# A change to a kernel

A Trainium2 kernel in Tile. Each change is traced through the code before it is run; then its result is given, and at the end why.

## The inputs

From the reference program:

~~~python
D_MODEL = 1024
BATCH = 1
SEQ = 256
DEPTH = 1
MIX_WIDTH = D_MODEL
GMLP_WIDTH = MIX_WIDTH // 2
RWKV_WIDTH = MIX_WIDTH - GMLP_WIDTH
HEAD_DIM = 64
GMLP_HEADS = GMLP_WIDTH // HEAD_DIM
RWKV_HEADS = RWKV_WIDTH // HEAD_DIM
CHUNK = 128
DECAY_LORA = 32
ICLR_LORA = 32
GATE_LORA = 96
RWKV_PROJ = 3 * RWKV_WIDTH + DECAY_LORA + ICLR_LORA + GATE_LORA
IN_WIDTH = 2 * GMLP_WIDTH + RWKV_PROJ
N_GROUPS = 4
EXPERTS_PER_GROUP = 8
N_EXPERTS = N_GROUPS * EXPERTS_PER_GROUP
TOP_K = 2
EXPERT_HIDDEN = 512
MOE_BLOCK = 128
RMS_EPS = 1e-6
LN_EPS = 1e-5
GN_EPS = 64e-5
DEPTH_2 = 2
N_HEADS = 16
HEAD_DIM_2 = D_MODEL // N_HEADS
D_FF = ((8 * D_MODEL // 3 + 127) // 128) * 128
CONV_WIDTH = 3
Q_BLOCK = 128
N_MIXERS = 2
N_MOD = 6
N_SB_LAYERS = (DEPTH_2 + 1) // 2
N_FOX_LAYERS = DEPTH_2 // 2
_drawn_inputs = setup_inputs
def setup_inputs(seed=0):
    out = dict(first_inputs(seed))
    for name, value in second_inputs(seed + 1).items():
        if name != "x":
            out[name + "_2"] = value
    return out
def setup_inputs(seed=0):
    import zlib
    import numpy as np
    out = dict(_drawn_inputs(seed))
    spreads = {}
    factors = {'ada_b': 3.933,
     'norm1_g': 2.835,
     'gmlp_ln_w': 6.356,
     'gmlp_ln_b': 8.0,
     'gmlp_bs': 2.789,
     'rwkv_w2': 5.931,
     'rwkv_k_k': 39.128,
     'rwkv_k_a': 4.669,
     'rwkv_gn_w': 6.802,
     'rwkv_gn_b': 47.864,
     'norm2_g': 3.02,
     'router_group_b': 8.0,
     'router_expert_b': 8.0,
     'g_mix_post_2': 2.745,
     'g_ffn_post_2': 2.895,
     'b_conv_2': 7.998}
    for name, (base, spread) in spreads.items():
        noise = np.random.default_rng([zlib.crc32(name.encode()), seed]).standard_normal(out[name].shape)
        drawn = base * np.exp(spread * noise) if base else spread * noise
        out[name] = __import__('jax').numpy.asarray(drawn.astype(out[name].dtype))
    for name, factor in factors.items():
        out[name] = (out[name] * factor).astype(out[name].dtype)
    return out
~~~

## The kernel

This version passes the check below. Parts that the changes do not touch are left out, as marked.

~~~python
import math
from contextlib import ExitStack
from functools import partial
from itertools import accumulate, chain, count
import numpy as np
import concourse.bass as bass
import concourse.tile as tile
from concourse import mybir
F32 = mybir.dt.float32
F32R = mybir.dt.float32r
BF16 = mybir.dt.bfloat16
I32 = mybir.dt.int32
AF = mybir.ActivationFunctionType
OP = mybir.AluOpType
PSUM = bass.MemoryType.PSUM
AX = mybir.AxisListType
D = 1024
S = 256
KT = 8
HD = 64
EPS = 1e-6
BIG = 6
MORE = 2
GROUPS = (range(0, 10), range(10, 16))
EARLY = {4: "em", 3: "ay", 11: "oo", 17: "xg"}
ORDER = (0, 1, 2, 5, 6, 7, 8, 9, 10, 3, 4, 11, 12, 13, 14, 15, 16, 17)
FILL_A = (0, 0, 2, 8, 0, 2)
FILL_P = (0, 4, 2)
FILL_E = 3
FILL = (((1, 1, 1, 1, 1, 2, 1, 0), 2, (1, 2, 1, 1, 1, 1, 1, 0) + (1,) * 10 + (0,) * 4, 3),
        ((0, 0, 0, 0, 1, 1, 0, 0), 2, (1,) * 4 + (0,) * 18, 0))
ENDV = (1, 2, 3, 4, 6, 7)
ENDO = (0, 2, 3, 7)
PREF = 2
PREL = 2
PREV = 3
ONACT = (1, 2, 3)
_E = mybir.EngineType
MAN = {_E.Activation, _E.DVE}
_N = dict(c=8, n1g=8, c2=8, bias=144, mu=14, a0=4, k_k=4, k_a=4, gn_w=4, gn_b=4, r_k=4, n2g=8, fng=8, mpre=16, fpre=16,
          mpost=16, fpost=16, gbs=8, b_fg=1, conv=176)
COLS = dict(zip(_N, accumulate(_N.values(), initial=0)))
NPAR = sum(_N.values())
def bcast_rows(ap, n=128):
    return bass.AP(tensor=ap.tensor, offset=ap.offset, ap=[[0, n]] + [list(x) for x in ap.ap])
def block(ctx, tc, A, out, dbg=None):
    nc = tc.nc
    PE, ACT, DVE, POOL, SP = nc.tensor, nc.scalar, nc.vector, nc.gpsimd, nc.sync
    const = ctx.enter_context(tc.tile_pool(name="const", bufs=1))
    ring = ctx.enter_context(tc.tile_pool(name="ring", bufs=6))
    slots = lambda p: partial(p.tile, tag="w")
    rings = [slots(ring)]
    bigp = ctx.enter_context(tc.tile_pool(name="big", bufs=BIG))
    def big8(name, shape, dt=F32):
        return bigp.tile(shape, dt, name=name, tag="w")
    split = []
    psum = ctx.enter_context(tc.tile_pool(name="psum", bufs=4, space=PSUM))
    def dump(name, ap):
        if dbg is not None:
            dbg(nc, name, ap)
    def pmm():
        return psum.tile([128, 512], F32, tag="mm", name="pmm")
    def pacc():
        return psum.tile([128, 512], F32, tag="acc", name="pacc")
    jp = const.tile([128, 128], F32, name="jp")
    POOL.iota(jp, pattern=[[1, 128]], base=0, channel_multiplier=-1, allow_small_or_imprecise_dtypes=True)
    ident = const.tile([128, 128], F32, name="ident")
    DVE.tensor_scalar(ident, jp, 0.0, None, op0=OP.is_equal)
    gte = const.tile([128, 2, 128], F32, name="gte")
    gt, ge = gte[:, 0, :], gte[:, 1, :]
    DVE.tensor_scalar(gt, jp, 0.0, None, op0=OP.is_gt)
    DVE.tensor_scalar(ge, jp, 0.0, None, op0=OP.is_ge)
    sel = const.tile([128, 1], F32, name="sel")
    DVE.tensor_tensor(sel, ident[:, 0:1], ident[:, 32:33], op=OP.add)
    DVE.tensor_tensor(sel, sel, ident[:, 64:65], op=OP.add)
    DVE.tensor_tensor(sel, sel, ident[:, 96:97], op=OP.add)
    par = const.tile([128, NPAR], F32, name="par")
    SP.dma_start(out=par, in_=A["par"])
    x_sb = const.tile([128, 2, D], F32, name="x_sb")
    for i in range(2):
        SP.dma_start(out=x_sb[:, i, :], in_=A["x"][0, 128 * i:128 * i + 128, :])
    def colr(key, n, o=0):
        return par[:, COLS[key] + o:COLS[key] + o + n]
    def col(key, i):
        return colr(key, 1, i)
    csil = const.tile([128, 8], F32, name="csil")
    ACT.activation(csil, colr("c2", 8), AF.Silu)
    cvec = [colr("c", 8), csil]
    wfr = const.tile([128, KT, 52], F32, name="wfr")
    wf, rw = wfr[:, :, 0:16], wfr[:, :, 16:52]
    rb = const.tile([128, 36], F32, name="rb")
    io8 = const.tile([128, 8], F32, name="io8")
    POOL.iota(io8, pattern=[[1, 8]], base=0, channel_multiplier=0, allow_small_or_imprecise_dtypes=True)
    slot = const.tile([128, 64], F32, name="slot")
    POOL.iota(slot, pattern=[[1, 64]], base=-1000, channel_multiplier=0, allow_small_or_imprecise_dtypes=True)
    ones = const.tile([128, 128], F32, name="ones")
    POOL.memset(ones, 1.0)
    def staging(shape, name):
        rings.append(rings.pop(0))
        return rings[-1](shape, F32, name=name)
    def load_cols(w, c0, n):
        t = staging([128, 8, 256], "wcols")
        SP.dma_start(out=t[:, :, 0:n], in_=w.rearrange("(k p) c -> p k c", p=128)[:, :, c0:c0 + n])
        return t
    def load_rows(w, r0, n=2):
        t = staging([128, 2, 1024], "wrows")
        SP.dma_start(out=t[:, 0:n, :], in_=w[r0:r0 + 128 * n, :].rearrange("(k p) c -> p k c", p=128))
        return t
    def load_runs(w, k, k0, n):
        t = staging([128, n, w.shape[1]], "wruns")
        SP.dma_start(out=t, in_=w.rearrange("(p k) c -> p k c", k=k)[:, k0:k0 + n, :])
        return t
    gate = []
    def split_w(src, ahead=False):
        sh = list(src.shape)
        n = sh[1] * sh[2]
        if ahead:
            hl = big8("hilo", [128, 2, 1024], F32R)
            hl = [hl[:, 0, :], hl[:, 1, :]]
        else:
            hl = [split[-1].tile([128, 1024], F32R, name="w" + t, tag=t) for t in ("hi", "lo")]
        hi, lo = (t[:, 0:n].rearrange("p (a b) -> p a b", a=sh[1]) for t in hl)
        with ExitStack() as behind:
            for i in gate:
                behind.enter_context(tc.issue_after(i))
            ACT.activation(hi, src, AF.Copy)
            (POOL if ahead else DVE).tensor_tensor(lo, src, hi.bitcast(F32), op=OP.subtract)
        return hi, lo
    gmp = ctx.enter_context(tc.tile_pool(name="gm", bufs=1))
    modc = const.tile([128, 18, 8], F32, name="modc")
    done = set()
    gv = [pmm]
    on_dve = []
    def modulation(w, which, m, r0, each=False):
        j = (r0 // 4) + m
        c = cvec[which]
        groups = lambda a: a.rearrange("p (a g j) -> p g a j", g=4, j=32)
        def products(p, lhsT, rhs, first, last):
            n = rhs.shape[1] // 4
            for g in range(4):
                PE.matmul(p[32 * g:32 * g + 32, 0:n].rearrange("p (a j) -> p a j", j=32), lhsT, groups(rhs)[:, g],
                          start=first, stop=last, skip_group_check=True)
        def columns(src, o):
            n = src.shape[1] // 32
            t = gmp.tile([128, 256], F32, name="gt")[:, 0:32 * n]
            DVE.transpose(out=t, in_=src)
            DVE.tensor_tensor(modc[:, j, o:o + n], t.rearrange("p (a i) -> p a i", i=32)[:, :, 0],
                              colr("bias", n, 8 * j + o), op=OP.add)
        cb = lambda kt: c[:, kt:kt + 1].to_broadcast([128, 32])
        if each:
            for q in range(4):
                wt = load_cols(w, 1024 * m + 256 * q, 256)
                p = pmm()
                for kt in range(KT):
                    products(p, cb(kt), wt[:, kt, :], kt == 0, kt == KT - 1)
# ... lines 156 to 158 left out
        else:
            dve = bool(on_dve)
            acc = on_dve[0].tile([128, 1024], F32, name="gm") if dve else gmp.tile([128, 256], F32, name="ga", bufs=2)
            for q in range(4):
                wt = load_rows(w[:, 1024 * m:1024 * m + 1024], 256 * q)
                if dve:
                    with ExitStack() as behind:
                        for i in gate:
                            behind.enter_context(tc.issue_after(i))
                        for kt in range(2 * q, 2 * q + 2):
                            if kt == 0:
                                DVE.tensor_scalar(acc, wt[:, 0, :], c[:, 0:1], None, op0=OP.mult)
                            else:
                                DVE.scalar_tensor_tensor(acc, wt[:, kt % 2, :], c[:, kt:kt + 1], acc, op0=OP.mult,
                                                         op1=OP.add)
                else:
                    p = gv[-1]()
                    for kt in range(2 * q, 2 * q + 2):
                        products(p, cb(kt), wt[:, kt % 2, :], kt == 2 * q, kt == 2 * q + 1)
                    if q == 0:
                        ACT.activation(acc, p[:, 0:256], AF.Copy)
                    else:
                        DVE.tensor_tensor(acc, p[:, 0:256], acc, op=OP.add)
                if q < 3:
# ... lines 183 to 192 left out
    def fill(n):
        for _ in range(n):
            next(mods, None)
    def need(*js):
        while not done.issuperset(js):
            next(mods)
    nrm = ctx.enter_context(tc.tile_pool(name="nrm", bufs=2))
    def rsqrt(v, name="rsq"):
        n = v.shape[1]
        sh = [v.shape[0], n]
        yt = nrm.tile([128, n], F32, name=name + "y", tag=f"rsy{n}")
        it = nrm.tile([128, n], I32, name=name + "i", tag=f"rsi{n}")
        ht = nrm.tile([128, n], F32, name=name + "h", tag=f"rsh{n}")
        tt = nrm.tile([128, n], F32, name=name + "t", tag=f"rst{n}")
# ... lines 207 to 210 left out
        for _ in range(3):
            if n <= 2:
# ... lines 213 to 215 left out
                for j in range(n):
                    c = slice(j, j + 1)
                    DVE.scalar_tensor_tensor(y[:, c], t[:, c], 1.5, y[:, c], op0=OP.add, op1=OP.mult)
            else:
                DVE.tensor_tensor(t, y, y, op=OP.mult)
                DVE.tensor_tensor(t, t, h, op=OP.mult)
                DVE.scalar_tensor_tensor(y, t, 1.5, y, op0=OP.add, op1=OP.mult)
        return y
    LNEXP = "natural_log_exp_and_others"
    epsc = const.tile([128, 1], F32, name="epsc")
    POOL.memset(epsc, EPS)
    def act_set(name):
        tc.keep_in_program_order(ACT.preload_act_table_set(name))
    def square_sum(src, ss):
        j = nrm.tile([128, D], BF16, name="sqj", bufs=1)[:, 0:src.shape[1]]
        ACT.activation(j, src, AF.Square, accum_out=ss)
    def logs(ss, h, b):
        y = nrm.tile([128, 1], F32, name="rsy", bufs=4)
        ACT.activation(y, ss, AF.Ln, scale=1.0 / D, bias=b)
        ACT.activation(y, y, AF.Exp, scale=-0.5)
        return y, h
    def newton(y, h):
        t, r = (nrm.tile([128, 1], F32, name="rs" + n, bufs=4) for n in "tr")
        DVE.scalar_tensor_tensor(t, y, h, y, op0=OP.mult, op1=OP.mult)
        DVE.scalar_tensor_tensor(r, t, 1.5, y, op0=OP.add, op1=OP.mult)
        return r
    def rstd(ss):
        h = nrm.tile([128, 1], F32, name="rsh", bufs=4)
        DVE.tensor_scalar(h, ss, -0.5 / D, -0.5 * EPS, op0=OP.mult, op1=OP.add)
        return newton(*logs(ss, h, epsc))
    class Rstd:
        def __init__(self):
            self.s = nrm.tile([128, 2], F32, name="ss2", bufs=4)
            self.b, self.hb, self.h = (nrm.tile([128, 1], F32, name="rs" + n, bufs=4) for n in ("b", "hb", "h"))
        def square(self, n, src):
            square_sum(src, self.s[:, n:n + 1])
        def first(self):
            DVE.tensor_scalar(self.b, self.s[:, 0:1], 1.0 / D, EPS, op0=OP.mult, op1=OP.add)
            DVE.tensor_scalar(self.hb, self.s[:, 0:1], -0.5 / D, -0.5 * EPS, op0=OP.mult, op1=OP.add)
        def second(self):
            DVE.scalar_tensor_tensor(self.h, self.s[:, 1:2], -0.5 / D, self.hb, op0=OP.mult, op1=OP.add)
            self.y = logs(self.s[:, 1:2], self.h, self.b)
        def end(self):
            return newton(*self.y)
    def rstd_x(i):
        ss = nrm.tile([128, 1], F32, name="ssx", bufs=4)
        square_sum(x_sb[:, i, :], ss)
        return rstd(ss)
    def norm_T(G, SH, hi, lo):
        dg = [nrm.tile([128, 128], F32, name="dg") for _ in range(2)]
        for i in range(2):
            DVE.tensor_scalar(dg[i], ident, rstd_x(i), None, op0=OP.mult)
        def turn(kt):
            p = pmm()
            for i in range(2):
                PE.matmul(p[:, 128 * i:128 * i + 128], x_sb[:, i, 128 * kt:128 * kt + 128], dg[i], start=i == 0,
                          stop=i == 1, skip_group_check=True)
            ACT.activation(hi[:, kt, :], p[:, 0:256], AF.Identity, scale=G[:, kt:kt + 1], bias=SH[:, kt:kt + 1])
            f = nrm.tile([128, S], F32, name="hf")
            DVE.tensor_scalar(f, p[:, 0:256], G[:, kt:kt + 1], SH[:, kt:kt + 1], op0=OP.mult, op1=OP.add)
            DVE.tensor_tensor(lo[:, kt, :], f, hi[:, kt, :].bitcast(F32), op=OP.subtract)
        return turn
    def flip(src, dg, d, G, SH, hi, lo, banks):
        ps = {}
        def turn(i, *kts):
            for kt in kts:
                p = ps[i, kt] = banks[kt % len(banks)]()[:, 0:128]
                PE.matmul(p, src[:, i, 128 * kt:128 * kt + 128], dg[i], start=True, stop=True)
                h = ACT.activation(hi[:, kt, 128 * i:128 * i + 128], p, AF.Identity, scale=G[:, kt:kt + 1],
                                   bias=SH[:, kt:kt + 1])
            return h
        def rest(i, *kts):
            for kt in kts:
                ts = slice(128 * i, 128 * i + 128)
                p = ps[i, kt]
                f = nrm.tile([128, S], F32, name="hf", bufs=2)[:, 0:128]
                if kt % 2 and i:
                    ACT.activation(f, p, AF.Identity, scale=G[:, kt:kt + 1], bias=SH[:, kt:kt + 1])
                else:
                    DVE.tensor_scalar(f, p, G[:, kt:kt + 1], SH[:, kt:kt + 1], op0=OP.mult, op1=OP.add)
                e = POOL if kt % 2 else DVE
                l = e.tensor_tensor(lo[:, kt, ts], f, hi[:, kt, ts].bitcast(F32), op=OP.subtract)
            return l
        def both(kt):
# ... lines 300 to 304 left out
            f = nrm.tile([128, S], F32, name="hf", bufs=2)
            if kt in ONACT:
                ACT.activation(f, p[:, 0:S], AF.Identity, scale=G[:, kt:kt + 1], bias=SH[:, kt:kt + 1])
            else:
                DVE.tensor_scalar(f, p[:, 0:S], G[:, kt:kt + 1], SH[:, kt:kt + 1], op0=OP.mult, op1=OP.add)
            e = POOL if kt % 2 else DVE
            return h, e.tensor_tensor(lo[:, kt, :], f, hi[:, kt, :].bitcast(F32), op=OP.subtract)
        if len(banks) > 1:
            hl = [both(kt) for kt in range(KT)]
            h, d = hl[7][0], hl[6][1]
        else:
            turn(0, 0), rest(0, 0)
            for kt in range(1, 4):
# ... lines 318 to 326 left out
    def mm3(p, a, b, first, last):
        PE.matmul(p, a[0], b[0], start=first, stop=False, skip_group_check=True)
        PE.matmul(p, a[0], b[1], start=False, stop=False, skip_group_check=True)
        PE.matmul(p, a[1], b[0], start=False, stop=last, skip_group_check=True)
    def rows_ahead(w, n):
        def pieces():
            for k2 in range(4):
                wt = load_rows(w, 256 * k2)
                for a in range(2):
                    yield split_w(wt[:, a:a + 1, :], ahead=2 * k2 + a < n)
        it = pieces()
        return chain([next(it) for _ in range(n)], it)
    def bcast_cols(dst, c):
        for n in range(2):
            p = pmm()
            for a in range(4):
                PE.matmul(p[:, 128 * a:128 * a + 128], c[:, 4 * n + a:4 * n + a + 1].to_broadcast([128, 128]), ident,
                          start=a == 0, stop=a == 3, skip_group_check=True)
            ACT.activation(dst[:, 512 * n:512 * n + 512], p, AF.Copy)
    with ExitStack() as c1:
        pool = c1.enter_context(tc.tile_pool(name="blk1", bufs=1))
        split.append(c1.enter_context(tc.tile_pool(name="split1", bufs=2)))
        act_set(LNEXP)
        G1 = const.tile([128, 8], F32, name="G1")
# ... lines 351 to 353 left out
        def qf(name):
            return pool.tile([128, 1032], F32, name=name, tag="q", bufs=11)
        def qt(name):
            return qf(name)[:, 0:1024].rearrange("p (a b) -> p a b", a=4)
# ... lines 358 to 360 left out
        omu = pool.tile([128, 14], F32, name="omu")
        DVE.tensor_scalar(omu, colr("mu", 14), -1.0, 1.0, op0=OP.mult, op1=OP.add)
        oka = pool.tile([128, 4], F32, name="oka")
        DVE.tensor_scalar(oka, colr("k_a", 4), -1.0, 1.0, op0=OP.mult, op1=OP.add)
        tI = pool.tile([128, 128], I32, name="tI")
        sI = pool.tile([128, 128], I32, name="sI")
        POOL.iota(tI, pattern=[[0, 128]], base=0, channel_multiplier=1)
        POOL.iota(sI, pattern=[[1, 128]], base=0, channel_multiplier=0)
        off = pool.tile([128, 6, 128], F32, name="off")
        offT = pool.tile([128, 128], F32, name="offT")
        mq = pool.tile([128, 128], F32, name="mq")
# ... lines 372 to 381 left out
        EH = math.exp(-0.5)
        cmx = pool.tile([128, 129], F32, name="cmx")
# ... lines 384 to 386 left out
        hsel = pool.tile([128, 4, 8], F32, name="hsel")
        DVE.memset(hsel, 0.0)
        bones = pool.tile([128, 128], F32, name="bones")
# ... lines 390 to 394 left out
        hselT = pool.tile([8, 4, 128], F32, name="hselT")
# ... lines 396 to 403 left out
        def rows(k2):
            for f in first:
                next(f)
            return load_rows(w_in[:, 0:1024], 256 * k2)
        def head(k2):
            for f in first:
                next(f)
            c = slice(2 * k2, 2 * k2 + 2)
            DVE.scalar_tensor_tensor(G1[:, c], modc[:, 1, c], 1.0, colr("n1g", 8)[:, c], op0=OP.add, op1=OP.mult)
            turn(2 * k2), turn(2 * k2 + 1)
        def products(kt, w):
            hi, lo = split_w(w[:, kt % 2:kt % 2 + 1, :])
            for i in range(2):
                ts = slice(128 * i, 128 * i + 128)
                for n in range(2):
                    ns = slice(512 * n, 512 * n + 512)
                    mm3(zp[i][n], (hh[:, kt, ts], hl[:, kt, ts]), (hi[:, 0, ns], lo[:, 0, ns]), kt == 0, kt == 7)
# ... lines 421 to 445 left out
        w2a = pool.tile([128, 512], F32, name="w2a", tag="tmp2", bufs=3)[0:33]
        SP.dma_start(out=w2a[0:32, :], in_=A["rwkv_w2"][0])
        SP.dma_start(out=w2a[32:33, :], in_=A["rwkv_w0"])
        a2t = pool.tile([128, 512], F32, name="a2t", tag="tmp2", bufs=3)[0:64]
        SP.dma_start(out=a2t[32:64, :], in_=A["rwkv_a2"][0])
        g2t = pool.tile([128, 512], F32, name="g2t", tag="tmp2", bufs=3)[0:96]
        SP.dma_start(out=g2t, in_=A["rwkv_g2"][0])
        def proj_T(c0, n, ms, sink):
            wt = load_cols(w_in, c0, n)
            b = 0
            for w in ms:
                hi, lo = split_w(wt[:, :, b:b + w])
                b += w
                p = pmm()
                for kt in range(KT):
                    mm3(p[0:w, 0:S], (hi[:, kt, :], lo[:, kt, :]), (hh[:, kt, :], hl[:, kt, :]),
                        kt == 0, kt == KT - 1)
                sink(p)
        def mix(dst, p, w, mi):
            ACT.activation(dst, p[0:w, 0:S], AF.Copy, scale=omu[0:w, mi:mi + 1])
            DVE.scalar_tensor_tensor(dst[:, 1:S], p[0:w, 0:S - 1], colr("mu", 1, mi)[0:w], dst[:, 1:S],
                                     op0=OP.mult, op1=OP.add)
        zl = pool.tile([64, S], F32, name="zl")
        zg = pool.tile([96, S], F32, name="zg")
        lor = [(zl, 64, 12), (zg, 96, 13)]
        proj_T(2560, 160, [64, 96], lambda p: mix(lor[0][0], p, *lor.pop(0)[1:]))
        def three(dst, c0, mi):
            n = [0]
            def sink(p):
                mix(dst[:, n[0], :], p, 128, mi + n[0])
                n[0] += 1
            for c in range(2):
                proj_T(c0 + 256 * c, 256, [128, 128], sink)
        kT = qt("kT")
        three(kT, 1536, 4)
        twx = pool.tile([33, S], F32, name="twx")
# ... lines 482 to 510 left out
        lsc = pool.tile([128, 4], F32, name="lsc")
# ... lines 512 to 514 left out
        for q in range(4):
            sq = pool.tile([128, S], F32, name="sq", tag="tmp1", bufs=3)
            ACT.activation(sq, kT[:, q, :], AF.Square, scale=col("k_k", q))
            for i in range(2):
                PE.matmul(rn[:, 8 * i:8 * i + 8], sq[:, 128 * i:128 * i + 128], hsel[:, q, :],
                          start=q == 0 and i == 0, stop=q == 3, skip_group_check=True)
        rv = pool.tile([128, 16], F32, name="rv")
        DVE.tensor_scalar(rv, rn[:, 0:16], 1e-24, None, op0=OP.max)
# ... lines 523 to 530 left out
        for i in range(2):
            bst = pool.tile([128, 6], F32, name="bst", bufs=2)
            bag = pool.tile([128, 2], F32, name="bag", bufs=2)
            DVE.bn_stats(bst, vg[:, i, :])
            DVE.bn_aggr(bag, bst)
            lv = pool.tile([128, 1], F32, name="lv", bufs=2)
# ... lines 537 to 552 left out
        rnT = pool.tile([8, S], F32, name="rnT")
# ... lines 554 to 557 left out
        AR = b8("AR").rearrange("p (q c x) t -> p q c x t", q=4, c=2)
        Bt, Kt, km = qt("Bt"), qt("Kt"), qt("km")
        b8h = lambda n: b8(n).rearrange("p (h c) t -> p h (c t)", h=8)
        BP, KP = b8h("BP"), b8h("KP")
# ... lines 562 to 565 left out
        for q in range(4):
            p = pmm()
            PE.matmul(p[:, 0:S], hselT[:, q, :], rnT, start=True, stop=True)
            kk = pool.tile([128, S], F32, name="kk", tag="tmp1", bufs=3)
# ... lines 570 to 595 left out
        V = tok(qt("V"), 2)
# ... lines 597 to 601 left out
        BK = tok(qt("BK"), 2)
# ... lines 603 to 607 left out
        NT, RB, XT = b8("NT"), b8("RB"), b8("XT")
        pm = [pacc(), pacc()]
        py = [pacc(), pacc()]
# ... lines 611 to 625 left out
        for q in range(4):
            fill(FILL_A[1])
            for e in range(2):
# ... lines 629 to 634 left out
                ma = pool.tile([128, 2, 2, 128], F32, name="ma", tag="tmp2", bufs=3)
# ... lines 636 to 646 left out
        Y, W = b8("Y"), b8("W")
# ... lines 648 to 650 left out
        def products(g, lhsT, rhs):
            p = pmm()
            for sl in range(4):
                PE.matmul(p[:, 128 * sl:128 * sl + 128], lhsT[:, 4 * g + sl, :],
                          rhs if len(rhs.shape) == 2 else rhs[:, 4 * g + sl, :], start=sl == 0, stop=sl == 3,
                          skip_group_check=True)
            return v4(p)
        flat = lambda a: a.rearrange("p c t -> p (c t)")
        def turn_blocks(g):
            DVE.transpose(out=flat(Y[:, G4[g]]), in_=flat(XT[:, G4[g]]))
# ... lines 661 to 672 left out
        WC = pool.tile([128, 16, 32], F32, name="WC", tag="tmp2", bufs=3)
        def blocks(p, o, lhsT, rhs):
            for sl in range(16):
                PE.matmul(p[o:o + 32, 32 * sl:32 * sl + 32], lhsT[:, sl, :], rhs[:, sl, :], start=sl == 0, stop=sl == 15,
                          skip_group_check=True)
# ... lines 678 to 706 left out
        def project_out(kt):
            p = pmm()
            for i in range(2):
                src = ug if kt < 4 else yb
                PE.transpose(p[:, 128 * i:128 * i + 128], src[:, i, 128 * (kt % 4):128 * (kt % 4) + 128], ident)
            if kt < 4:
                ACT.activation(yh[:, kt, :], p[:, 0:S], AF.Copy)
                DVE.tensor_tensor(yl[:, kt, :], p[:, 0:S], yh[:, kt, :].bitcast(F32), op=OP.subtract)
            else:
                q = kt - 4
                yf = pool.tile([128, S], F32, name="yf", tag="tmp1", bufs=3)
# ... lines 718 to 729 left out
        U = tok(qt("U"), 2)
        st = pool.tile([128, 8, 64], F32, name="st")
        POOL.memset(st, 0.0)
        ysq2 = tok(qt("ysq"), 16)
        for c in range(2):
# ... lines 735 to 758 left out
            for h in range(8):
                o = slice(64 * h, 64 * h + 64)
                PE.matmul(p[:, o], RB[:, 8 * c + h, :], U[:, c, o], start=h == 0, stop=c == 0 and h == 7, skip_group_check=True)
            if c:
                for q in range(4):
# ... lines 764 to 767 left out
        for i in range(2):
            y3 = yb[:, i, :].rearrange("p (h v) -> p h v", v=64)
            s1 = pool.tile([128, 8], F32, name="s1", bufs=2)
# ... lines 771 to 775 left out
            s2 = pool.tile([128, 8], F32, name="s2", bufs=2)
# ... lines 777 to 800 left out
    with ExitStack() as c2:
        pool = c2.enter_context(tc.tile_pool(name="blk2", bufs=1, reuse_waits="tile"))
        G2 = pool.tile([128, 8], F32, name="G2")
        DVE.scalar_tensor_tensor(G2, modc[:, 4, :], 1.0, colr("n2g", 8), op0=OP.add, op1=OP.mult)
        big = lambda n: pool.tile([128, D], F32, name=n, tag="big", bufs=1)
# ... lines 806 to 812 left out
        xT = pool.tile([128, KT, S], F32, name="xT", tag="xg", bufs=2)
        for kt in range(KT):
# ... lines 815 to 817 left out
            if kt % 2:
                ACT.activation(xT[:, kt, :], p[:, 0:S], AF.Copy)
            else:
                DVE.tensor_copy(xT[:, kt, :], p[:, 0:S])
        pl = pmm()
        for i in range(2):
            for kt in range(KT):
                PE.matmul(pl[:, 64 * i:64 * i + 36], xT[:, kt, 128 * i:128 * i + 128], rw[:, kt, :],
                          start=i == 0 and kt == 0, stop=kt == KT - 1, skip_group_check=True)
        r = [rstd_x(i) for i in range(2)]
        need(5)
        need(6, 7)
        L = pool.tile([128, 2, 36], F32, name="L")
        for i in range(2):
            DVE.scalar_tensor_tensor(L[:, i, :], pl[:, 64 * i:64 * i + 36], r[i], rb, op0=OP.mult, op1=OP.add)
        t8 = lambda n, k=8: pool.tile([128, 2, k], F32, name="r_" + n)
        bb = lambda a, k: a.to_broadcast([128, 2, k])
        def first_max(v, k, n):
            m = t8(n + "m", 1)
            DVE.tensor_reduce(m, v, axis=AX.X, op=OP.max)
            c = t8(n + "c", k)
            DVE.tensor_tensor(c, v, bb(m, k), op=OP.is_equal)
            DVE.scalar_tensor_tensor(c, c, -64.0, io8[:, None, 0:k].to_broadcast([128, 2, k]), op0=OP.mult, op1=OP.add)
            f = t8(n + "f", 1)
            DVE.tensor_reduce(f, c, axis=AX.X, op=OP.min)
            o = t8(n + "o", k)
            DVE.tensor_tensor(o, c, bb(f, k), op=OP.is_equal)
            return m, o
# ... lines 846 to 852 left out
        pr = pool.tile([128, 2, 8, 4], F32, name="pr")
# ... lines 854 to 874 left out
        M = pool.tile([128, 2, 32], F32, name="M")
        Wt = pool.tile([128, 2, 32], F32, name="Wt")
# ... lines 877 to 888 left out
        most = pool.tile([128, 1], F32, name="most")
        DVE.tensor_reduce(most, pc[:, 0:32], axis=AX.X, op=OP.max)
        mosti = pool.tile([128, 1], I32, name="mosti")
        DVE.tensor_copy(mosti, most)
        pos = pool.tile([128, 2, 32], F32, name="pos")
# ... lines 894 to 896 left out
        vI = pool.tile([128, 24], I32, name="vI")
# ... lines 898 to 900 left out
        rowm = pool.tile([128, 24], F32, name="rowm")
        DVE.tensor_scalar(rowm[:, 0:16], vI[:, 0:16], 7.0, None, op0=OP.is_le)
        vge = pool.tile([128, 16], F32, name="vge")
# ... lines 904 to 906 left out
        GS = pool.tile([128, 16], F32, name="GS")
        p = pmm()
        for n, c in enumerate((G2, S2)):
            cm = pool.tile([128, 8, 16], F32, name="cm", bufs=2)
# ... lines 911 to 916 left out
        xh = pool.tile([128, 2, D], F32R, name="xh")
        xl = pool.tile([128, 2, D], F32R, name="xl")
# ... lines 919 to 925 left out
        more = c2.enter_context(tc.tile_pool(name="more", bufs=MORE, reuse_waits="tile"))
        gu_runs = lambda j: [partial(load_runs, w[2 * j + a], KT, 4 * n, 4) for w in (wg, wu) for n in range(2) for a in range(2)]
        dn_runs = lambda j: [partial(load_runs, wd[2 * j + a], 4, 2 * f2, 2) for f2 in range(2) for a in range(2)]
        later = iter([f for g in GROUPS for j in [*g, None] for f in
                      (gu_runs(j) if j is not None else []) + (dn_runs((g[-1] if j is None else j - 1)) if j != g[0] else [])])
        kept = [slots(pl) for pl in [bigp] * 4 + [ring] * 6 + [bigp] * (BIG - 4) + [more] * MORE]
        first = [next(later) for _ in ORDER]
        ahead = [None] * len(first)
        rest = iter(kept)
        for j in ORDER:
            rings[:] = [partial(pool.tile, tag=EARLY[j], bufs=1 + (EARLY[j] == "xg")) if j in EARLY else next(rest)]
            ahead[j] = first[j]()
        rings[:] = kept
        taken = count()
        def staged_moe():
            k = next(taken)
            t = next(later, None) if k not in EARLY else None
            if t:
                ahead.append(t())
            return ahead.pop(0)
        def crowded():
            tmp = lambda n, shape, tag, b, dt=F32: pool.tile(shape, dt, name=n, tag=tag, bufs=b)
            xo, yo = (tmp(n, [128, KT, 256], "xg", 2) for n in ("xo", "yo"))
            yo = yo.rearrange("p a b -> p (a b)").rearrange("p (i c) -> p i c", i=2)
            Do = tmp("Do", [128, 2, 256], "D4", 2, F32R)
            Dt = ac2[0].rearrange("p (b s) -> p b s", b=2)
            sl2, aco = (tmp(n, [128, 256], "DT", 2) for n in ("sl2", "aco"))
            gup = tmp("gup", [128, 2, KT, 128], "oo", 1)
            gup, dn, to = [gup[:, 0], gup[:, 1]], yf2, hT2[0]
            n_most = nc.values_load(mosti[0:1, 0:1], min_val=0, max_val=S)
            with tc.If(n_most > 64):
                with tc.tile_pool(name="over", bufs=1) as op_, tc.For_i(0, 32) as e:
                    pe_ = op_.tile([128, 2, 1], F32, name="pe_")
                    we_ = op_.tile([128, 2, 1], F32, name="we_")
# ... lines 960 to 973 left out
                    wo = op_.tile([128, 2, 1], F32, name="wo")
# ... lines 975 to 984 left out
                    for b in range(2):
                        bs = slice(128 * b, 128 * b + 128)
                        ao = [pmm(), pmm()]
                        for f in range(4):
                            fs = slice(128 * f, 128 * f + 128)
                            pgu = pmm()
                            for m, (w, t) in enumerate(zip((wg, wu), gup)):
                                SP.dma_start(out=t, in_=w[bass.ds(e, 1), :, fs].rearrange("a (p k) c -> p (a k) c", k=KT))
                                for kt in range(KT):
                                    PE.matmul(pgu[:, 128 * m:128 * m + 128], t[:, kt, :], xo[:, kt, bs], start=kt == 0 and m == 0,
                                              stop=kt == KT - 1, skip_group_check=True)
                            for n in range(2):
                                SP.dma_start(out=dn[n], in_=wd[bass.ds(e, 1), fs, 512 * n:512 * n + 512].rearrange("a p c -> (a p) c"))
                            ACT.activation(aco[:, 0:128], pgu[:, 0:128], AF.Silu)
                            DVE.tensor_tensor(aco[:, 0:128], aco[:, 0:128], pgu[:, 128:256], op=OP.mult)
                            for n in range(2):
                                PE.matmul(ao[n], aco[:, 0:128], dn[n], start=f == 0, stop=f == 3)
                        for n in range(2):
                            ACT.activation(yo[:, b, 512 * n:512 * n + 512], ao[n], AF.Copy, scale=wo[:, b, :])
                    for i in range(2):
                        for n in range(2):
                            ns = slice(512 * n, 512 * n + 512)
                            p = pmm()
                            for b in range(2):
                                PE.matmul(p, Dt[:, b, 128 * i:128 * i + 128], yo[:, b, ns], start=b == 0, stop=b == 1)
                            DVE.tensor_tensor(to, p, ga2[:, ns], op=OP.mult)
                            DVE.tensor_tensor(x_sb[:, i, ns], x_sb[:, i, ns], to, op=OP.add)
        em = pool.tile([128, 4, 512], F32, name="em")
        ay = pool.tile([128, 4, 512], F32, name="ay")
        fnb = em[:, 0:2, :].rearrange("p a b -> p (a b)")
        hT2, ac2, yf2 = ([t[:, j + a, :] for a in range(2)] for t, j in ((em, 2), (ay, 0), (ay, 2)))
        yp = [[pacc() for _ in range(2)] for _ in range(2)]
        S_ = {}
        lc = lambda e: slice(64 * (e % 4), 64 * (e % 4) + 64)
        fp = lambda t: t.rearrange("s (p f) -> s f p", f=4)
        def gather(quad):
            D4 = pool.tile([128, 2, 4, 64], F32R, name="D4", bufs=2)
            for i in range(2):
                DVE.tensor_tensor(D4[:, i], pos[:, i, 4 * quad:4 * quad + 4, None].to_broadcast([128, 4, 64]),
                                  slot[:, None, :].to_broadcast([128, 4, 64]), op=OP.is_equal)
            xg = pool.tile([128, KT, 256], F32, name="xg", bufs=2)
            for kt in range(KT):
                p = pmm()
                n = 0
                for i in range(2):
                    for hx in (xh, xl):
                        PE.matmul(p[:, 0:256], hx[:, i, 128 * kt:128 * kt + 128],
                                  D4[:, i].rearrange("p e s -> p (e s)"), start=n == 0, stop=n == 3)
                        n += 1
                if kt % 2:
                    ACT.activation(xg[:, kt, :], p[:, 0:256], AF.Identity, scale=G2r[:, kt:kt + 1], bias=S2r[:, kt:kt + 1])
                else:
                    DVE.tensor_scalar(xg[:, kt, :], p[:, 0:256], G2r[:, kt:kt + 1], S2r[:, kt:kt + 1], op0=OP.mult, op1=OP.add)
            S_["quad", quad] = D4, xg
        def widen(j):
            xg = S_["quad", j // 2][1]
            p = pmm()
            for n in range(2):
                wt = [staged_moe() for a in range(2)]
                for k in range(4):
                    kt = 4 * n + k
                    for a in range(2):
                        PE.matmul(p[64 * a:64 * a + 64, :], xg[:, kt, lc(2 * j + a)], wt[a][:, k, :], start=kt == 0,
                                  stop=kt == KT - 1, skip_group_check=True)
            return p
        def gated(j, p):
            a4 = ac2[j % 2].rearrange("s (f p) -> s f p", f=4)
            ACT.activation(a4, fp(p), AF.Silu)
            if j == 15:
                act_set(LNEXP)
            return a4
        def turned(j):
            p = pmm()
            for f in range(4):
                PE.transpose(p[:, 128 * f:128 * f + 128], ac2[j % 2][:, 128 * f:128 * f + 128], ident)
            hT = hT2[j % 2].rearrange("p (f s) -> p f s", f=4)
            ACT.activation(hT, p.rearrange("p (f s) -> p f s", f=4), AF.Copy)
        def places(j):
            D4 = S_["quad", j // 2][0]
            pr_ = j % 2
            Dp = [D4[:, i, 2 * pr_:2 * pr_ + 2, :].rearrange("p e s -> p (e s)").bitcast(F32) for i in range(2)]
            p = pmm()
            for i in range(2):
                PE.transpose(p[:, 128 * i:128 * i + 128], Dp[i], ident)
            DT = pool.tile([128, S], F32R, name="DT", bufs=2)
            ACT.activation(DT, p[:, 0:S], AF.Copy)
            p = pmm()
            for i in range(2):
                PE.matmul(p[:, 0:2], Dp[i], Wt[:, i, 2 * j:2 * j + 2], start=i == 0, stop=i == 1)
            wsl = pool.tile([128, 1], F32, name="wsl", bufs=2)
            for a in range(2):
                DVE.tensor_copy(wsl[64 * a:64 * a + 64], p[64 * a:64 * a + 64, a:a + 1])
            S_["pair", j] = DT, wsl
        def narrow(j):
            wsl = S_["pair", j][1]
            hT = hT2[j % 2].rearrange("p (f s) -> p f s", f=4)
            pd = [pmm(), pmm()]
            for f2 in range(2):
                wt = [staged_moe() for a in range(2)]
                for b in range(2):
                    f = 2 * f2 + b
                    for n in range(2):
                        for a in range(2):
                            PE.matmul(pd[n][64 * a:64 * a + 64, :], hT[:, f, 64 * a:64 * a + 64],
                                      wt[a][:, b, 512 * n:512 * n + 512], start=f == 0, stop=f == 3,
                                      skip_group_check=True)
            o = pool.tile([128, 2, D], F32R, name="o", tag="oo")
            oh, ol = o[:, 0, :], o[:, 1, :]
            for n in range(2):
                ns = slice(512 * n, 512 * n + 512)
                yf = yf2[n]
                DVE.scalar_tensor_tensor(yf, pd[n], wsl, ga2[:, ns], op0=OP.mult, op1=OP.mult)
                ACT.activation(oh[:, ns], yf, AF.Copy)
                DVE.tensor_tensor(ol[:, ns], yf, oh[:, ns].bitcast(F32), op=OP.subtract)
            S_["out", j] = oh, ol
        def scatter(j):
            DT = S_["pair", j][0]
            oh, ol = S_["out", j]
            for n in range(2):
                ns = slice(512 * n, 512 * n + 512)
                for i in range(2):
                    PE.matmul(yp[i][n], DT[:, 128 * i:128 * i + 128], oh[:, ns], start=j == 0, stop=False,
                              skip_group_check=True)
                    PE.matmul(yp[i][n], DT[:, 128 * i:128 * i + 128], ol[:, ns], start=False, stop=j == 15,
                              skip_group_check=True)
            if j == 12:
                for i in range(2):
                    for n in range(2):
                        PE.matmul(yp[i][n], ident, x_sb[:, i, 512 * n:512 * n + 512], start=False, stop=False,
                                  skip_group_check=True)
                bcast_cols(fnb, colr("fng", 8))
        for g in GROUPS:
            with tc.manual_schedule(engines={_E.PE}):
                before, done2 = None, None
                for j in [*g, None]:
                    if j is not None:
                        if j % 2 == 0:
                            gather(j // 2)
                        a4 = gated(j, widen(j))
                    if before is not None:
                        turned(before)
                    if done2 is not None:
                        scatter(done2)
                    if before is not None:
                        places(before)
                    if j is not None:
                        DVE.tensor_tensor(a4, a4, fp(widen(j)), op=OP.mult)
                    if j == 0:
                        ga2 = big("ga2")
                        bcast_cols(ga2, modc[:, 5, :])
                    if before is not None:
                        narrow(before)
                    done2, before = before, j
                scatter(g[-1])
            if g[0] == 0:
                crowded()
        rings[:] = [slots(ring)]
        rows = rows_ahead(A["w_qkv_2"][0][:, 2048:3072], PREL)
        dump("x2", x_sb)
        tf = big8("tf", [128, 2, D])
        sx, st = ([nrm.tile([128, 4], F32, name=n, bufs=2) for _ in range(2)] for n in ("ssx4", "sst4"))
        dg = [nrm.tile([128, 128], F32, name="dg") for _ in range(2)]
        hs = [nrm.tile([128, 1], F32, name="rsh", bufs=4) for _ in range(2)]
        halves = [slice(0, 512), slice(512, 1024)]
        with tc.manual_schedule(engines=MAN):
            for i in range(2):
                for n, ns in enumerate(halves):
                    DVE.tensor_tensor(tf[:, i, ns], yp[i][n], fnb[:, ns], op=OP.mult)
            for i in range(2):
                for n, ns in enumerate(halves):
                    square_sum(yp[i][n], sx[i][:, n:n + 1])
                    square_sum(tf[:, i, ns], st[i][:, n:n + 1])
                DVE.tensor_tensor(sx[i][:, 2:3], sx[i][:, 0:1], sx[i][:, 1:2], op=OP.add)
                DVE.tensor_scalar(sx[i][:, 3:4], sx[i][:, 2:3], EPS / D, EPS * EPS, op0=OP.mult, op1=OP.add)
                DVE.scalar_tensor_tensor(st[i][:, 2:3], st[i][:, 0:1], 1.0 / D, sx[i][:, 3:4], op0=OP.mult, op1=OP.add)
                DVE.tensor_scalar(st[i][:, 3:4], st[i][:, 2:3], -0.5, None, op0=OP.mult)
                DVE.scalar_tensor_tensor(hs[i], st[i][:, 1:2], -0.5 / D, st[i][:, 3:4], op0=OP.mult, op1=OP.add)
                q = newton(*logs(st[i][:, 1:2], hs[i], st[i][:, 2:3]))
                d = DVE.tensor_scalar(dg[i], ident, q, None, op0=OP.mult)
        hh, hl = (big8(n, [128, KT, S], F32R) for n in ("hh", "hl"))
        need(6, 7)
        gc = const.tile([128, 8], F32, name="gc0")
        DVE.scalar_tensor_tensor(gc, modc[:, 7, :], 1.0, colr("mpre", 8), op0=OP.add, op1=OP.mult)
        with tc.manual_schedule(engines=MAN):
            flip(tf, dg, d, gc, modc[:, 6, :], hh, hl, (pmm,))
        fill(FILL_E)
        r3 = [rstd(s4[:, 2:3]) for s4 in sx]
    with ExitStack() as c3:
        pool = c3.enter_context(tc.tile_pool(name="blk3", bufs=1))
        split.append(c3.enter_context(tc.tile_pool(name="split3", bufs=4)))
        lt = pool.tile([128, 128], F32R, name="lt")
        DVE.tensor_scalar(lt, jp, 0.0, None, op0=OP.is_lt)
        one = pool.tile([128, 128], F32R, name="one")
        DVE.tensor_copy(one, ones)
        def mask(ly):
            t = pool.tile([128, 384], F32, name="mask")
            DVE.memset(t, 0.0)
            for b in (0, 2):
                DVE.tensor_scalar(t[:, 128 * b:128 * b + 128], jp, 0.0, -1e30, op0=(OP.is_le, OP.is_gt)[ly], op1=OP.mult)
            return t
        kz = [pool.tile([128, 2, S], F32, name=f"kz{i}") for i in range(2)]
        kq = [pool.tile([128, 2, S], F32, name=f"kq{i}") for i in range(2)]
        for t in kz:
            POOL.memset(t, 0.0)
        XR = [slice(64, 65), slice(0, 1)]
        E2 = [slice(0, 64), slice(64, 128)]
        diag = lambda a: a.rearrange("p (b t) -> p b t", b=3)[:, 0:3:2, :]
        gt2 = gt[:, None, :].to_broadcast([128, 2, 128])
        def half(acc, i, *todo):
            ts = slice(128 * i, 128 * i + 128)
            for n in range(2):
                ns = slice(512 * n, 512 * n + 512)
                for a, w, first, last in todo:
                    mm3(acc[i][n], (a[0][:, ts], a[1][:, ts]), (w[0][:, 0, ns], w[1][:, 0, ns]), first, last)
        def act_stationary(rows, lh, acc, ends):
            todo = []
            for kt, w in enumerate(rows):
                todo.append(((lh[0][:, kt, :], lh[1][:, kt, :]), w, kt == 0, kt == 7))
                if kt in ends:
                    for i in range(2):
                        half(acc, i, *todo)
                    todo = []
        def post(ly, acc, gb, G=None, SH=None, hi=None, lo=None, banks=(pmm,)):
            t = big8("pt", [128, 2, D])
            half_ = [slice(0, 512), slice(512, 1024)]
            dg, r = [None] * 2, [None] * 2
            ra, rx = ([Rstd() for _ in range(2)] for _ in range(2))
            def gain(i, n):
                DVE.tensor_tensor(t[:, i, half_[n]], acc[i][n], gb[:, half_[n]], op=OP.mult)
            def add(i, n):
                r[i] = r[i] or ra[i].end()
                xs = x_sb[:, i, half_[n]]
                DVE.scalar_tensor_tensor(xs, t[:, i, half_[n]], r[i], xs, op0=OP.mult, op1=OP.add)
            def again(i):
                for n in range(2):
                    rx[i].square(n, x_sb[:, i, half_[n]])
            def diag(i):
                dg[i] = nrm.tile([128, 128], F32, name="dg")
                return DVE.tensor_scalar(dg[i], ident, rx[i].end(), None, op0=OP.mult)
            if G is None:
                for i in range(2):
                    for n in range(2):
                        ra[i].square(n, acc[i][n])
                        gain(i, n)
                    ra[i].first(), ra[i].second(), add(i, 0), add(i, 1)
                return
            with tc.manual_schedule(engines=MAN):
                ra[0].square(0, acc[0][0]), ra[0].first(), gain(0, 0)
                ra[0].square(1, acc[0][1]), ra[0].second(), add(0, 0), gain(0, 1), add(0, 1)
                ra[1].square(0, acc[1][0]), again(0), ra[1].first(), rx[0].first(), rx[0].second(), gain(1, 0)
                ra[1].square(1, acc[1][1]), ra[1].second(), diag(0), add(1, 0), gain(1, 1), add(1, 1)
                again(1), rx[1].first(), rx[1].second()
                fill(FILL[ly][1 if len(banks) > 1 else 3])
                d = diag(1)
                flip(x_sb, dg, d, G, SH, hi, lo, banks)
        gc = pool.tile([128, 4, 8], F32, name="gc", bufs=2)
        hT2 = lambda n: big8(n, [128, KT, S], F32R)
        for i in range(2):
            DVE.tensor_scalar(x_sb[:, i, :], tf[:, i, :], r3[i], None, op0=OP.mult)
        dump("x3", x_sb)
        for ly in range(2):
            md = lambda m: modc[:, 6 + 6 * ly + m, :]
            wq = A["w_qkv_2"][ly]
            cc = colr("conv", 88, 88 * ly)
            gb = [pool.tile([128, D], F32, name=f"gb{i}", bufs=1) for i in range(2)]
            if ly == 1:
                wfh = pool.tile([128, KT, 16], F32R, name="wfh")
                wfl = pool.tile([128, KT, 16], F32R, name="wfl")
                ACT.activation(wfh, wf, AF.Copy)
                DVE.tensor_tensor(wfl, wf, wfh.bitcast(F32), op=OP.subtract)
                p = pmm()
                for kt in range(KT):
                    mm3(p[0:16, 0:S], (wfh[:, kt, :], wfl[:, kt, :]), (hh[:, kt, :], hl[:, kt, :]), kt == 0, kt == KT - 1)
                lf = pool.tile([16, S], F32, name="lf")
                la = pool.tile([16, S], F32, name="la")
                bf = colr("b_fg", 1)[0:16]
                DVE.tensor_scalar(lf, p[0:16, 0:S], bf, 0.0, op0=OP.add, op1=OP.min)
                ACT.activation(la, p[0:16, 0:S], AF.Abs, bias=bf)
                ACT.activation(la, la, AF.Exp, scale=-1.0)
                ACT.activation(la, la, AF.Ln, bias=1.0)
                DVE.tensor_tensor(lf, lf, la, op=OP.subtract)
                lft = pool.tile([128, 2, 16], F32, name="lft")
# ... lines 1267 to 1270 left out
                cum = pool.tile([128, 2, 16], F32, name="cum")
# ... lines 1272 to 1276 left out
                nc16 = pool.tile([16, S], F32, name="nc16")
# ... lines 1278 to 1297 left out
            wide = lambda n, dt=F32, tag=None: pool.tile([128, 2, 384], dt, name=n, tag=tag or n, bufs=2)
            blocks3 = lambda a: a.rearrange("p e (b t) -> p e b t", b=3)
            staged = {}
            def project(pq):
# ... lines 1302 to 1305 left out
                for n in "qk":
# ... lines 1307 to 1313 left out
                    elif ly == 0:
                        mv = kq[pq % 2][:, 0, :]
                        ACT.activation(mv, p[:, 0:S], AF.Copy, scale=HD ** -0.5)
                    else:
                        mv = kq[pq % 2]
                        for e in range(2):
# ... lines 1320 to 1322 left out
            def stick_scores(pq, z1, mv):
# ... lines 1324 to 1329 left out
                lm = pool.tile([128, D], F32, name="gm")[:, 0:768].rearrange("p (e b) -> p e b", e=2)
# ... lines 1331 to 1361 left out
            def forget_scores(pq, z1, mv):
# ... lines 1363 to 1368 left out
                for e in range(2):
                    h = 2 * pq + e
                    nm = pool.tile([128, 2], F32, name="nm", bufs=4)
                    sm = pool.tile([128, 2], F32, name="sm", bufs=4)
# ... lines 1373 to 1382 left out
            def forget_weights(pp):
                at = wide("at", tag="hi")
                at = [at[:, e, :] for e in range(2)]
                for e in range(2):
                    pa = pacc()
                    for b in range(3):
                        PE.transpose(pa[:, 128 * b:128 * b + 128], pp[e][:, 128 * b:128 * b + 128], ident)
                    ACT.activation(at[e], pa[:, 0:384], AF.Copy)
                return at
# ... lines 1392 to 1426 left out
            def down(i, *fs):
                for f in fs:
                    if len(late[f]) == 2:
                        late[f] = (late[f][0], split_w(late[f][1]), f == 0, f == 21)
                half(acc, i, *[late[f] for f in fs])
            for f2 in range(11):
# ... lines 1433 to 1435 left out
                for b in range(2):
# ... lines 1437 to 1439 left out
                    for wt in (wgt, wut):
                        p = pmm()
                        hi, lo = pre.pop(0) if pre else split_w(wt[:, :, o])
                        for kt in range(KT):
                            mm3(p[:, 0:S], (hi[:, kt, :], lo[:, kt, :]), (hh[:, kt, :], hl[:, kt, :]), kt == 0, kt == KT - 1)
                        pgu.append(p)
                    g, u = pgu
                    cv = pool.tile([128, S], F32, name="cv", bufs=3)
# ... lines 1448 to 1454 left out
                    ah = pool.tile([128, S], F32R, name="ah", bufs=3)
                    al = pool.tile([128, S], F32R, name="al", bufs=3)
# ... lines 1457 to 1476 left out
            if ly == 0:
                need(12, 13)
                gc = pool.tile([128, 4, 8], F32, name="gc", bufs=2)
                DVE.scalar_tensor_tensor(gc[:, 0, :], modc[:, 13, :], 1.0, colr("mpre", 8, 8), op0=OP.add, op1=OP.mult)
                hh, hl = hT2("hh"), hT2("hl")
                post(ly, acc, gb[1], gc[:, 0, :], modc[:, 12, :], hh, hl)
            else:
                post(ly, acc, gb[1])
            dump(f"xf{ly}", x_sb)
# ... lines 1486 to 1489 left out
_INS = ['x', 'ada_w', 'w_in', 'gmlp_ln_w', 'gmlp_ln_b', 'gmlp_ws', 'rwkv_w0', 'rwkv_w2', 'rwkv_a2',
# ... lines 1491 to 1508 left out
def kernel(**inputs):
# ... lines 1510 to 1514 left out
    for name, a in lay_out(inputs).items():
        arrays[f"in_{name}_dram"] = a
        aps[name] = nc.dram_tensor(f"in_{name}_dram", a.shape, mybir.dt.from_np(a.dtype), kind="ExternalInput").ap()
    out = nc.dram_tensor("out_0_dram", (1, S, D), F32, kind="ExternalOutput").ap()
# ... lines 1519 to 1523 left out
~~~

## The check

Each version is built for the chip and then run in the instruction-level simulator with its race detector on. The run must end, and the outputs must be finite and agree with the reference within bounds. A version can fail by a data race, a semaphore race, a deadlock, NaN or inf, wrong values, a read of memory that it has not written, or a refusal by the build. The simulator fills memory that was never written with NaN and refuses most reads of bytes that still belong to an earlier tile. Tile gives a tile its slot at its first write; tiles of one tag take their slots in the order in which the code first writes them, while other ready work may be reordered; a deadlock over slots is found when the kernel is built.

## Change 1, to the kernel above

~~~diff
--- before.py
+++ after.py
@@ -22,7 +22,7 @@
 BIG = 6
 MORE = 2
 GROUPS = (range(0, 10), range(10, 16))
-EARLY = {4: "em", 3: "ay", 11: "oo", 17: "xg"}
+EARLY = {4: "em", 3: "ay", 11: "oo", 12: "xg"}
 ORDER = (0, 1, 2, 5, 6, 7, 8, 9, 10, 3, 4, 11, 12, 13, 14, 15, 16, 17)
 FILL_A = (0, 0, 2, 8, 0, 2)
 FILL_P = (0, 4, 2)
@@ -1116,23 +1116,26 @@
         for g in GROUPS:
             with tc.manual_schedule(engines={_E.PE}):
                 before, done2 = None, None
+                gather(g[0] // 2)
                 for j in [*g, None]:
                     if j is not None:
-                        if j % 2 == 0:
-                            gather(j // 2)
                         a4 = gated(j, widen(j))
-                    if before is not None:
-                        turned(before)
+                        if before is not None:
+                            turned(before)
                     if done2 is not None:
                         scatter(done2)
                     if before is not None:
                         places(before)
                     if j is not None:
                         DVE.tensor_tensor(a4, a4, fp(widen(j)), op=OP.mult)
+                    else:
+                        turned(before)
                     if j == 0:
                         ga2 = big("ga2")
                         bcast_cols(ga2, modc[:, 5, :])
                     if before is not None:
+                        if j is not None and j % 2 and j + 1 in g:
+                            gather((j + 1) // 2)
                         narrow(before)
                     done2, before = before, j
                 scatter(g[-1])
~~~

### Trace

1. The hunks.
   - `EARLY` key 17 becomes 12: staged load 12, not 17, takes tag "xg" (bufs 2) of `pool`. The slots of the initial loads 13–17 shift.
   - `gather(g[0] // 2)` moves before the trip loop: tags "D4" and "xg", PSUM tag "mm".
   - The per-even-`j` gather goes.
   - `turned(before)` is nested under `j is not None`, with an `else: turned(before)` after `places`: `ac2`, `hT2`, "mm".
   - `gather((j + 1) // 2)` is added before `narrow(before)` on odd trips.

2. Numbering of the loads. `gu_runs(j)` yields 2·2·2 = 8 and `dn_runs` yields 4. Thus expert pair 0 has 0–7, pair 1 has 8–15, `dn_runs(0)` has 16–19 and pair 2 has 20–27. One `widen` pops four. Trip 0 pops 0–3 and 4–7; trip 1 pops 8–11, then 12–15, then `narrow(0)` pops 16–19. Load 12 is the first up-weight block of pair 1. The pop order is unchanged, because `gather` calls no `staged_moe`.

3. Do tiles of "xg" form a cycle? First writes run `xT`, load 12, `xg0`, `xg1`. `xg0` can take `xT`'s slot after the router matmuls. `xg1` is now requested in trip 1 before `narrow(0)`, and needs the slot of load 12 or of `xg0`. Both are last read by `widen(1)`'s up call, which PE, in program order, passes before this gather. With key 17 the tile would have been read only in `narrow(0)`, behind the gather; the new key removes that cycle.

4. Do refills still match released slots? `kept` has 4 + 6 + 2 + 2 = 14 entries, and 18 − 4 initial loads use them: bigp 0,1,2,5; ring 6,7,8,9,10,13; bigp 14,15; more 16,17. A pop refills only under `k not in EARLY`, so k = 0,1,2,5 refill bigp, 6–10 and 13 ring, 14,15 bigp, 16,17 more. Each refill takes the slot that its own pop releases. From k = 18 the cycle of 14 repeats on refilled tiles. The match holds.

5. Shapes: load 12 is [128, 4, 512] fp32, 8 KiB, equal to `xT`'s 8·256·4. Load 17 is [128, 2, 1024], also 8 KiB, and goes to `more`, whose slots also serve [128, 4, 512]. No tag grows.

6. Can issuing load 12 before 13–17 stall SP for ever? It waits for `xT`'s first write and for earlier users of that memory. The printed `xT` copies and router products read nothing from loads 13–17, and `need(5)`, `need(6, 7)` precede these loads in the code. Only delay can follow.

7. Gather coverage. Group 0: `gather(0)`, then j = 1,3,5,7 give quads 1–4; at j = 9, 10 is not in `g`. Group 1: `gather(5)`, then j = 11, 13 give 6, 7; at j = 15, 16 is not in `g`. Every `S_["quad", j // 2]` is set before `widen(j)` reads it.

8. Is D4 overwritten early? In trip 3, `gather(2)` needs `D4_0`'s slot; its last reader is `places(1)` in trip 2, earlier on PE. `gather(3)` in trip 5 follows `places(3)` in trip 4. For `xg2` in trip 3, `xg0` was last read in trip 1. At the group's end, `places(9)` reads quad 4 before `crowded` asks for "D4" and "xg"; `gather(5)` stays after `crowded()`. The left-out lines of `crowded` are not needed for this.

9. PSUM "mm" has four slots. In trip 1 the gate product is freed by the Silu, the up product by the DVE multiply, and `places`' two banks by their copies. The gather's eight products are freed one by one by ACT or DVE writes into `xg1`, whose slot is free by step 3. `narrow` then takes two. No evacuation waits on a later matmul. Each product has its own bank, matching the Trainium skill's PSUM page, which wants engines kept apart by bank and quadrant.

10. Final trip: scatter(8), `places(9)`, then `turned(9)`, then `narrow(9)`. `ac2[1]` was finished by trip 9's multiply; `hT2[1]` is written before `narrow(9)` reads it. `scatter(8)` and `places(9)` touch neither. On other trips `turned` keeps its place. `before` is 9 or 15 in the `else`, never None.

11. Early "em", "ay", "oo": loads 4 and 3 are read in trip 0, before `turned(0)` and `gated(0)` write; load 11 in `widen(1)`'s gate call, before `narrow(0)` writes `o`. These stay closed.

12. No fault was found. The riskiest access is `xg1`'s write in trip 1 into load 12's slot; `12: "xg"` together with `DVE.tensor_tensor(a4, a4, fp(widen(j)), op=OP.mult)` standing before the gather closes it. The arithmetic and accumulation order are unchanged. The forecast is a pass.

Verdict before the run: it passes the check (chance of passing: 90 in 100).

### Result

The version passed the check. It also gave the right result on a Trainium2 chip.

## Why change 1 passed

A near version deadlocked:

~~~text
DeadlockException: Deadlock detected!
Tile xo_4278 (needed by I-4298, BassTileConditionalBlock from kernel.py::956) is waiting for a slot of tag 'xg' of pool 'blk2' (bufs=2); only 1 of that tag's slots is held (by xg_4129), but this control-flow block can't start until as many are free as its body uses.
Tile wruns_4618 (needed by I-4619, InstDMACopy from kernel.py::111) is waiting for a slot of tag 'w' of pool 'ring' (bufs=6); all of that tag's slots are held by wruns_4062, wruns_4064, wruns_4101, wruns_4103, wruns_4113, wruns_4115.
[cut]
~~~

From that version to this one:

~~~diff
--- before.py
+++ after.py
@@ -1117,6 +1117,5 @@
             with tc.manual_schedule(engines={_E.PE}):
                 before, done2 = None, None
-                if g[0] == 0:
-                    gather(0)
+                gather(g[0] // 2)
                 for j in [*g, None]:
                     if j is not None:
@@ -1136,5 +1135,5 @@
                         bcast_cols(ga2, modc[:, 5, :])
                     if before is not None:
-                        if j is not None and j % 2 and j < 15:
+                        if j is not None and j % 2 and j + 1 in g:
                             gather((j + 1) // 2)
                         narrow(before)
~~~

The easiest place to break is the boundary between the two groups. `crowded()` runs after group 0, and its `xo` and `yo` both take tag "xg", `bufs=2`, so both slots must be free before its `tc.If` block starts. `j + 1 in g` keeps this right: at j = 9, 10 is outside `range(0, 10)`, so no gather runs there. Quad 5 is gathered by `gather(g[0] // 2)`, 10 // 2 = 5, at the start of group 1, after `crowded()`.

The near version had `j < 15` and gathered ahead of the loop only in group 0. At j = 9 it ran `gather(5)` before `crowded()`. That xg, likely `xg_4129`, is read only by `widen(10)` and `widen(11)`, behind the block. The message says the block needs as many free slots as its body uses and that `xg_4129` holds one. Block and reader thus wait on each other. The six held ring tiles are likely group 1 weights whose readers also lie behind it. The all-slots rule comes from the message; the order comes from the code.

Inside a group, `xg1` in trip 1 follows the up `widen(1)`, the last reader of load 12 and `xg0`, so a slot comes free.

The trace in hindsight. The forecast was right. Step 7 decided it: "at j = 9, 10 is not in `g`", completed by step 8's "`gather(5)` stays after `crowded()`", which names the two gather tags of pool `blk2` among the four of that pool that `crowded` asks for ("xg", "D4", "DT", "oo"). Step 12 gave the riskiest place as `xg1` in trip 1; the near run shows the group boundary broke in practice, a place steps 7 and 8 had closed. Recounted: 14 `kept` entries, 18 loads less 4 early, pops 8–11 and 12–15 in trip 1, quads 0–4 and 5–7. The pass settles the doubts over slot refills and the early load 12. Step 3's last sentence does not follow: with key 17 the early tile would hold one slot until `narrow(0)`, but `xg0`'s slot, which step 3 itself lets `xg1` take, comes free after the up `widen(1)`, so no cycle is shown. That version was not run.

To carry over. When a prefetch into a tag with few slots moves earlier in a loop split into groups, check the last trip of each group: a tile still live across a conditional block that does not use it, but needs every slot of that tag, stops the block from starting.
